# A change to a kernel

A Trainium2 kernel in Tile. Each change is traced through the code before it is run; then its result is given, and at the end why.

## The inputs

From the reference program:

~~~python
D_MODEL = 2048
BATCH = 1
SEQ = 256
DEPTH = 1
DEC_BATCH = 8
DEC_SEQ = 8
PAST_LEN = 2048
PAGE_SIZE = 128
MIX_WIDTH = D_MODEL
M_WIDTH = MIX_WIDTH // 2
M_HEADS = 4
M_DH = M_WIDTH // M_HEADS
G_WIDTH = MIX_WIDTH // 2
G_HEADS = 4
G_DK = G_WIDTH // 2 // G_HEADS
G_DV = G_WIDTH // G_HEADS
G_LOWRANK = 16
GLA_NORMALIZER = 16.0
D_FF = 11 * D_MODEL // 4
CONV_W = 3
CHUNK = 128
EPS = 1e-6
NEG_BIG = -1e30
kernel_name = "hybrid_mlstm_gla_convffn_step"
_drawn_inputs = setup_inputs
def setup_inputs(seed: int = 0) -> dict:
    key = jax.random.key(seed)
    ks = jax.random.split(key, 32)
    n_in = sum(_in_sizes())
    nrm = jax.random.normal
    f32 = jnp.float32
    return {
        "x_prompt": nrm(ks[0], (BATCH, SEQ, D_MODEL), f32),
        "x_sample": nrm(ks[1], (DEC_BATCH, DEC_SEQ, D_MODEL), f32),
        "state_mlstm_C": 0.05 * nrm(ks[2], (DEPTH, DEC_BATCH, M_HEADS, M_DH, M_DH), f32),
        "state_mlstm_n": 0.05 * nrm(ks[3], (DEPTH, DEC_BATCH, M_HEADS, M_DH), f32),
        "state_mlstm_m": nrm(ks[4], (DEPTH, DEC_BATCH, M_HEADS), f32),
        "state_gla_S": 0.05 * nrm(ks[5], (DEPTH, DEC_BATCH, G_HEADS, G_DK, G_DV), f32),
        "state_ffn_conv": nrm(ks[6], (DEPTH, DEC_BATCH, CONV_W - 1, D_FF), f32),
        "w_in": nrm(ks[7], (DEPTH, D_MODEL, n_in), f32) * D_MODEL ** -0.5,
        "mlstm_i_bias": 0.1 * nrm(ks[8], (DEPTH, M_HEADS), f32),
        "mlstm_f_bias": 3.0 + 0.5 * nrm(ks[9], (DEPTH, M_HEADS), f32),
        "gla_alpha_up": nrm(ks[10], (DEPTH, G_LOWRANK, G_HEADS * G_DK), f32) * G_LOWRANK ** -0.5,
        "gla_alpha_bias": 0.01 * nrm(ks[11], (DEPTH, G_HEADS * G_DK), f32),
        "mlstm_head_norm_w": 1.0 + 0.05 * nrm(ks[12], (DEPTH, M_WIDTH), f32),
        "gla_head_norm_w": 1.0 + 0.05 * nrm(ks[13], (DEPTH, G_WIDTH), f32),
        "w_branch_a": nrm(ks[14], (DEPTH, M_WIDTH, D_MODEL), f32) * M_WIDTH ** -0.5,
        "w_branch_b": nrm(ks[15], (DEPTH, G_WIDTH, D_MODEL), f32) * G_WIDTH ** -0.5,
        "w_out": nrm(ks[16], (DEPTH, D_MODEL, D_MODEL), f32) * D_MODEL ** -0.5,
        "norm_mix_w": 1.0 + 0.05 * nrm(ks[17], (DEPTH, D_MODEL), f32),
        "norm_ffn_w": 1.0 + 0.05 * nrm(ks[18], (DEPTH, D_MODEL), f32),
        "ffn_w_up": nrm(ks[19], (DEPTH, D_MODEL, D_FF), f32) * D_MODEL ** -0.5,
        "ffn_w_gate": nrm(ks[20], (DEPTH, D_MODEL, D_FF), f32) * D_MODEL ** -0.5,
        "ffn_conv_w": nrm(ks[21], (DEPTH, CONV_W, D_FF), f32) * CONV_W ** -0.5,
        "ffn_conv_b": 0.01 * nrm(ks[22], (DEPTH, D_FF), f32),
        "ffn_w_down": nrm(ks[23], (DEPTH, D_FF, D_MODEL), f32) * D_FF ** -0.5,
        "final_norm_w": 1.0 + 0.05 * nrm(ks[24], (D_MODEL,), f32),
    }
def setup_inputs(seed=0):
    import zlib
    import numpy as np
    out = dict(_drawn_inputs(seed))
    spreads = {}
    factors = {'gla_alpha_bias': 8.0,
     'mlstm_head_norm_w': 3.758,
     'gla_head_norm_w': 3.235,
     'ffn_conv_b': 8.0}
    for name, (base, spread) in spreads.items():
        noise = np.random.default_rng([zlib.crc32(name.encode()), seed]).standard_normal(out[name].shape)
        drawn = base * np.exp(spread * noise) if base else spread * noise
        out[name] = __import__('jax').numpy.asarray(drawn.astype(out[name].dtype))
    for name, factor in factors.items():
        out[name] = (out[name] * factor).astype(out[name].dtype)
    return out
~~~

## The kernel

This version passes the check below. Parts that the changes do not touch are left out, as marked.

~~~python
from contextlib import ExitStack
import concourse.bass as bass
import concourse.tile as tile
from concourse import mybir
from concourse.masks import make_identity
from concourse._compat import with_exitstack
F32 = mybir.dt.float32
F32R = mybir.dt.float32r
U8 = mybir.dt.uint8
AF = mybir.ActivationFunctionType
ALU = mybir.AluOpType
PSUM = bass.MemoryType.PSUM
P = 128
DM = 2048
NK = DM // P
T = 256
B = 8
S = 8
NS = B * S
N = T + NS
H = 4
DH = 256
DK = 128
DV = 256
DFF = 5632
NF = DFF // P
EPS = 1e-6
RAW = 4
NWARM = 8
BIG = 3.0e38
C_MQ, C_MK, C_MV, C_MO = 0, 1024, 2048, 3072
C_MI, C_MF = 4096, 4100
C_GQ, C_GK, C_GV, C_GR = 4104, 4616, 5128, 6152
C_AL, C_GA, C_GB = 7176, 7192, 9240
TOK = ((0, 128), (128, 128), (256, 64))
@with_exitstack
def step_kernel(ctx: ExitStack, tc: tile.TileContext, a: dict):
    nc = tc.nc
    cp = ctx.enter_context(tc.tile_pool(name="cp", bufs=1))
    tmps = ctx.enter_context(tc.tile_pool(name="tmps", bufs=8))
    ring = ctx.enter_context(tc.tile_pool(name="ring", bufs=3))
    ps = ctx.enter_context(tc.tile_pool(name="ps", bufs=4, space=PSUM))
    def big():
        return ps.tile([P, 512], F32, tag="big", name="big")
    def mx(name="mx"):
        return ps.tile([P, 512], F32, tag="mx", name=name)
    def tmp(name):
        return tmps.tile([P, N], F32, tag="tmp", name=name)
    w_in = a["w_in"][0]
    def weights(src, kc, mc):
        raw = ring.tile([P, kc, mc * P], F32, tag="raw", name="raw", bufs=RAW)
        nc.sync.dma_start(raw, src.rearrange("(k p) c -> p k c", p=P))
        hi = ring.tile([P, kc, mc * P], F32R, tag="wh", name="wh", bufs=3)
        lo = ring.tile([P, kc, mc * P], F32R, tag="wl", name="wl", bufs=3)
        nc.scalar.activation(hi, raw, AF.Copy)
        nc.vector.tensor_tensor(lo, raw, hi.bitcast(F32), op=ALU.subtract)
        return hi, lo
    def mm3(out, wh, wl, xh, xl, first, last):
        nc.tensor.matmul(out, wh, xh, start=first, stop=False)
        nc.tensor.matmul(out, wh, xl, start=False, stop=False)
        nc.tensor.matmul(out, wl, xh, start=False, stop=last)
    def part_product(out, w, c0, k0, nk, xh, xl, parts=None):
        hi, lo = parts or weights(w[k0 * P:(k0 + 4) * P, c0:c0 + 256], 4, 2)
        for m in range(2):
            for kk in range(4):
                k = k0 + kk
                mm3(out[m][:, :N], hi[:, kk, m * P:(m + 1) * P], lo[:, kk, m * P:(m + 1) * P],
                    xh[k], xl[k], k == 0, k == nk - 1)
    def product(w, c0, rows, xh, xl):
        out = [big(), big()]
        for k0 in range(0, rows // P, 4):
            part_product(out, w, c0, k0, rows // P, xh, xl)
        return out
    ident = cp.tile([P, P], F32, name="ident")
    make_identity(nc, ident)
    ones = cp.tile([P, P], F32, name="ones")
    nc.vector.memset(ones, 1.0)
    onesr = cp.tile([P, P], F32R, name="onesr")
    nc.vector.memset(onesr.bitcast(F32), 1.0)
    epsc = cp.tile([P, 1], F32, name="epsc")
    nc.gpsimd.memset(epsc, EPS)
    onec = cp.tile([P, 1], F32, name="onec")
    nc.vector.memset(onec, 1.0)
    mhalf = cp.tile([P, 3], F32, name="mhalf")
    nc.gpsimd.memset(mhalf, -0.5)
    warm = cp.tile([P, 1], F32, name="warm")
# ... lines 87 to 90 left out
    vecT = cp.tile([P, 52], F32, name="vecT")
    cwT = cp.tile([P, 2, 88], F32, name="cwT")
    rstd_bc = cp.tile([P, N], F32, name="rstd_bc")
    ibias = cp.tile([P, 1], F32, name="ibias")
    dram = ctx.enter_context(tc.tile_pool(name="dram", bufs=1, space=bass.MemoryType.DRAM))
    xT_d = [dram.tile([P, 4, N], F32, name=f"xTd{c}") for c in range(4)]
    hH = [cp.tile([P, N], F32R, name=f"hH{k}") for k in range(NK)]
    hL = [cp.tile([P, N], F32R, name=f"hL{k}") for k in range(NK)]
    def pool(name, bufs, side=None):
        p = tc.tile_pool(name=name, bufs=bufs, side=side, reuse_waits="tile")
        return p, p.__enter__()
    mg_pool, mg = pool("mg", 1)
    def evac_scaled(dst, pt, scale):
        nc.vector.scalar_tensor_tensor(dst, pt[:, :N], scale, rstd_bc, op0=ALU.mult, op1=ALU.mult)
    with tc.tile_pool(name="st", bufs=1) as st:
        vrow = st.tile([P, 3, P], F32, name="vrow")
        nmr = st.tile([16, P], F32, name="nmr")
        nc.scalar.dma_start(nmr, a["norm_mix_w"].rearrange("o (k p) -> (o k) p", p=P))
        nmw = st.tile([P, 16], F32, name="nmw")
# ... lines 110 to 112 left out
        xn = st.tile([P, 3, DM], F32, name="xn")
        def x_load(c):
            cs = slice(c * 512, (c + 1) * 512)
            nc.sync.dma_start(xn[:, 0:2, cs], a["x_prompt"][0].rearrange("(b p) c -> p b c", p=P)[:, :, cs])
            nc.sync.dma_start(xn[0:64, 2, cs], a["x_sample"].rearrange("b t c -> (b t) c")[:, cs])
        def x_chunk(c):
            xT = st.tile([P, 4, N], F32, name=f"xT{c}")
# ... lines 120 to 132 left out
        def token_scale():
            junk = st.tile([P, DM], F32, name="junk")
            rs = st.tile([P, 3], F32, name="rs")
# ... lines 136 to 141 left out
            for j, (t0, tn) in enumerate(TOK):
                lh = st.tile([P, P], F32, name=f"lh{j}")
# ... lines 144 to 148 left out
        def first(c0, c):
            return weights(w_in[4 * c * P:4 * (c + 1) * P, c0:c0 + 256], 4, 2)
# ... lines 151 to 166 left out
        gq, gk = (mg.tile([P, 2, N], F32, tag=t, name=t) for t in ("gq", "gk"))
# ... lines 168 to 191 left out
    def cw(j, c):
        return cwT[:, j // 2, (j % 2) * 44 + c:(j % 2) * 44 + c + 1]
    rows_d = dram.tile([4, 456], F32, name="rows")
    hn_d = [dram.tile([P, N], F32, name=f"hn{i}") for i in range(16)]
    with tc.tile_pool(name="mc", bufs=1, reuse_waits="tile") as mc, \
            tc.tile_pool(name="wk", bufs=2, reuse_waits="tile") as wk:
        def w320(name):
            return wk.tile([P, N], F32, tag="w320", name=name, bufs=8)
        def srows(t):
            return t.rearrange("p (q y) -> p q y", q=4)[:, :, 0:16].rearrange("p q (g t) -> p g q t", t=S)
        segmask = mg.tile([P, N], F32, name="segmask")
        nc.gpsimd.memset(segmask, 1.0)
# ... lines 204 to 207 left out
        pmask = mc.tile([P, 448], F32, name="pmask")
        nc.gpsimd.memset(pmask, 0.0)
        for c0 in (0, 256):
            nc.gpsimd.affine_select(pmask[:, c0:c0 + 128], pmask[:, c0:c0 + 128], pattern=[[1, 128]],
                                    compare_op=ALU.is_ge, fill=BIG, base=0, channel_multiplier=-1)
        sm = pmask[0:64, 384:448]
        nc.gpsimd.affine_select(sm, sm, pattern=[[1, 64]], compare_op=ALU.is_ge, fill=BIG, base=0,
                                channel_multiplier=-1)
        sm3 = sm.rearrange("p (b t) -> p b t", t=S)
        nc.gpsimd.affine_select(sm3, sm3, pattern=[[-S, B], [0, S]], compare_op=ALU.is_ge, fill=BIG, base=0,
                                channel_multiplier=1)
        nc.gpsimd.affine_select(sm3, sm3, pattern=[[S, B], [0, S]], compare_op=ALU.is_ge, fill=BIG, base=S - 1,
                                channel_multiplier=-1)
        i16 = mc.tile([P, 16], F32, name="i16")
        nc.gpsimd.memset(i16, 1.0)
        nc.gpsimd.affine_select(i16, i16, pattern=[[-S, 16]], compare_op=ALU.is_ge, fill=0.0, base=0,
                                channel_multiplier=1)
        nc.gpsimd.affine_select(i16, i16, pattern=[[S, 16]], compare_op=ALU.is_ge, fill=0.0, base=S - 1,
                                channel_multiplier=-1)
        nc.gpsimd.tensor_tensor(i16[:, 0:8], i16[:, 0:8], i16[:, 8:16], op=ALU.add)
        bm = mc.tile([P, 4], F32, name="bm")
        nc.gpsimd.tensor_tensor(bm, i16[:, 0:4], i16[:, 4:8], op=ALU.add)
        qz = mc.tile([P, 2, 272], F32, name="qz")
        nc.gpsimd.memset(qz, 0.0)
        qzv = qz.rearrange("p d (g x) -> p d g x", x=136)[:, :, :, 0:128].rearrange("p d g (q y) -> p d g q y", y=32)
        lvl = {}
        lvl_f = mg.tile([P, 64], F32, name="lvl_f")
        for h in (64, 32, 16, 8, 4, 2, 1):
            nb = 64 // h
            lv3 = lvl_f.rearrange("p (b t) -> p b t", t=h)
            nc.gpsimd.memset(lvl_f, 1.0)
            nc.gpsimd.affine_select(lv3, lv3, pattern=[[-2 * h, nb], [0, h]], compare_op=ALU.is_ge, fill=0.0,
                                    base=0, channel_multiplier=1)
            nc.gpsimd.affine_select(lv3, lv3, pattern=[[2 * h, nb], [0, h]], compare_op=ALU.is_ge, fill=0.0,
                                    base=h - 1, channel_multiplier=-1)
            m8 = mg.tile([P, 2, 64], U8, name=f"lvl{h}")
            nc.gpsimd.tensor_copy(m8[:, 0], lvl_f)
            nc.gpsimd.tensor_copy(m8[:, 1], lvl_f)
            lvl[h] = m8
        dg8 = mg.tile([P, 2, P], U8, name="dg8")
        nc.gpsimd.tensor_copy(dg8[:, 0], ident)
        nc.gpsimd.tensor_copy(dg8[:, 1], ident)
        alup = mc.tile([P, 512], F32R, name="alup")
        galS = mc.tile([P, N], F32R, name="galS")
        alur = wk.tile([P, 512], F32, tag="AT", name="alur")
# ... lines 253 to 259 left out
        mp9 = mc.tile([4, 9], F32, name="mp9")
# ... lines 261 to 264 left out
        n0T = mc.tile([P, 2, 32], F32, name="n0T")
# ... lines 266 to 269 left out
        graw = ring.tile([P, NK, 24], F32, tag="raw", name="graw", bufs=RAW)
# ... lines 271 to 274 left out
        for k0 in range(0, NK, 8):
            raw = graw[:, k0:k0 + 8]
            hi = ring.tile([P, 8, P], F32R, tag="wh", name="wh", bufs=3)
            lo = ring.tile([P, 8, P], F32R, tag="wl", name="wl", bufs=3)
# ... lines 279 to 287 left out
        galT = mg.tile([P, N], F32, name="galT")
# ... lines 289 to 297 left out
        gb5 = mg.tile([P, 5, N], F32, name="gb5")
# ... lines 299 to 320 left out
        gw = mc.tile([96, N], F32, name="gw")
# ... lines 322 to 328 left out
        R1 = wk.tile([P, 512], F32, tag="AT", name="R1")[0:4, 0:456]
# ... lines 330 to 342 left out
        me = mc.tile([4, 9], F32, name="me")
        nc.vector.tensor_copy(me[:, 0:1], mr[:, T - 1:T])
        nc.vector.tensor_copy(me[:, 1:9].unsqueeze(2), mrs[:, :, S - 1:S])
        nc.gpsimd.dma_start(a["o_m_p"][0].rearrange("o h -> h o"), me[:, 0:1])
        nc.gpsimd.dma_start(a["o_m_s"][0].rearrange("b h -> h b"), me[:, 1:9])
        dr = R1[:, N + 64:N + 72]
        nc.vector.tensor_tensor(dr.unsqueeze(2), mp9[:, 1:9].unsqueeze(2), M4s[:, :, S - 1:S], op=ALU.subtract)
        nc.scalar.activation(dr, dr, AF.Exp)
        we = w320("we")[0:4]
        nc.vector.tensor_tensor(we[:, 0:T], gw[0:4, 0:T], M4[:, T - 1:T].broadcast_to([4, T]), op=ALU.subtract)
        nc.vector.tensor_tensor(we[:, T:].rearrange("p (b t) -> p b t", t=S),
                                gw[0:4, T:].rearrange("p (b t) -> p b t", t=S),
                                M4s[:, :, S - 1:S].broadcast_to([4, B, S]), op=ALU.subtract)
        nc.scalar.activation(gw[32:36, 0:T], we[:, 0:T], AF.Exp)
        nc.scalar.activation(R1[:, N + 72:N + 136], we[:, T:], AF.Exp)
        pc = mx("mx6")
        for j, (t0, tn) in enumerate(TOK):
            nc.tensor.transpose(pc[:tn, j * 96:(j + 1) * 96], gw[:, t0:t0 + tn], ident[0:96, 0:96])
        nc.tensor.transpose(pc[:, 384:388], rp, ident[0:4, 0:4])
        cols = mc.tile([P, 3, 96], F32, name="cols")
        nc.vector.tensor_copy(cols[:, 0:2], pc[:, 0:192].rearrange("p (j c) -> p j c", j=2))
        nc.vector.tensor_copy(cols[0:64, 2], pc[0:64, 192:288])
        nc.vector.tensor_copy(cols[:, 2, 64:68], pc[:, 384:388])
        nc.gpsimd.dma_start(rows_d, R1)
        nT = mc.tile([P, 2, 36], F32, name="nT")
        asp = mc.tile([P, 2, P], F32R, name="asp")
        nc.gpsimd.memset(asp.bitcast(F32), 0.0)
        vH, vL, vs = (mc.tile([P, 2, 264], F32R, name=t)[:, :, 0:258] for t in ("vH", "vL", "vs"))
        for t, one in ((vH, 1.0), (vL, 0.0), (vs[0:64], 1.0), (vs[64:128], 0.0)):
            nc.gpsimd.memset(t[:, :, 256:258].bitcast(F32), one)
        def proj2(tag, c0, scale):
            t = (wk if tag == "v" else mg).tile([P, 2, N], F32, tag=tag, name=tag, bufs=1)
            for m, pt in enumerate(product(w_in, c0, DM, hH, hL)):
                evac_scaled(t[:, m], pt, scale)
            return t
        def proj1(dst, c0, scale):
            pt = big()
            for k0 in (0, 8):
                hi, lo = weights(w_in[k0 * P:(k0 + 8) * P, c0:c0 + P], 8, 1)
                for kk in range(8):
                    k = k0 + kk
                    mm3(pt[:, :N], hi[:, kk], lo[:, kk], hH[k], hL[k], k == 0, k == NK - 1)
            evac_scaled(dst, pt, scale)
        def quads(name):
            t = w320(name)[:, 0:256]
            return t, t.rearrange("p (g r x) -> p g r x", g=2, r=4)
        def tok4(t):
            return t.rearrange("p (g x) -> p g x", g=2).unsqueeze(2).broadcast_to([P, 2, 4, 32])
        def natural(src):
            pa = mx("mx7")
            for j in range(2):
                for m in range(2):
                    nc.tensor.transpose(pa[:, j * 256 + m * P:j * 256 + (m + 1) * P], src[:, m, j * P:(j + 1) * P], ident)
            return pa
        def values(v):
            pb = mx("mx8")
            for m in range(2):
                vr, vr4 = quads("vr")
                nc.gpsimd.tensor_copy(vr4, tok4(v[:, m, T:]))
                for g in range(2):
                    nc.tensor.transpose(pb[:, g * 256 + m * P:g * 256 + (m + 1) * P], vr[:, g * P:(g + 1) * P], ident)
            pa = natural(v)
            pav = pa.rearrange("p (j e) -> p j e", j=2)
            nc.scalar.activation(vH[:, :, 0:256], pav, AF.Copy)
            nc.vector.tensor_tensor(vL[:, :, 0:256], pav, vH[:, :, 0:256].bitcast(F32), op=ALU.subtract)
            pbv = pb.rearrange("p (g e) -> p g e", g=2)
            nc.scalar.activation(vs[:, :, 0:256], pbv, AF.Copy)
            nc.vector.tensor_tensor(vs[64:128, :, 0:256], pbv[64:128], vs[64:128, :, 0:256].bitcast(F32), op=ALU.subtract)
            return vH, vL
        def sample_values(pi, A, w):
            for g in range(2):
                Ag = A[32 * g:32 * g + 32, 32 * g:32 * g + 32].rearrange("p (q t) -> p q t", t=S)
                def quad(r):
                    return asp[32 * r:32 * r + 32, g].rearrange("p (q y) -> p q y", q=4)[:, :, 8 * g:8 * g + 8]
                for r in (g, g + 2):
                    nc.scalar.activation(quad(r), Ag, AF.Copy)
                for r in (1 - g, 3 - g):
                    nc.vector.tensor_tensor(quad(r), Ag, quad(g).bitcast(F32), op=ALU.subtract)
            for g in range(2):
                nc.tensor.matmul(pi[:, 0:w], asp[:, g], vs[:, g, 0:w], start=False, stop=(g == 1))
        def numerators(name, A, vn, w):
            vH, vL = vn
            AH = wk.tile([P, 384], F32R, tag="AH", name="AH", bufs=1)
            AL = wk.tile([P, 384], F32R, tag="AL", name="AL", bufs=1)
            nc.scalar.activation(AH, A[:, 0:384], AF.Copy)
            nc.vector.tensor_tensor(AL, A[:, 0:384], AH.bitcast(F32), op=ALU.subtract)
            for blocks in (((0, 0),), ((0, P), (1, T))):
                po = mx(name)
                terms = [(x[:, c:c + P], v[:, j, 0:w]) for j, c in blocks for x, v in ((AH, vH), (AH, vL), (AL, vH))]
                for i, (x, v) in enumerate(terms):
                    nc.tensor.matmul(po[:, 0:w], x, v, start=(i == 0), stop=(i == len(terms) - 1))
                yield po
        def normed(po, wcols, i0, floor=None):
            sc = wk.tile([P, 3, 4], F32, tag="sc", name="sc")
# ... lines 437 to 442 left out
            for j in range(3):
                sq = w320("sq")[:, 0:256]
                nc.scalar.activation(sq, po[j][:, 0:256], AF.Square, accum_out=sc[:, j, 0:1],
                                     **(dict(scale=sc[:, j, 1:2]) if floor else {}))
            nc.vector.tensor_scalar(ss, ss, 1.0 / 256, EPS, op0=ALU.mult, op1=ALU.add)
            nc.gpsimd.tensor_tensor(ss, ss, mhalf, op=ALU.pow)
            if floor:
                nc.vector.tensor_tensor(ss, ss, rr, op=ALU.mult)
            hs = wk.tile([P, 3, 256], F32, tag="hs", name="hs", bufs=1)
            for j in range(3):
                if j < 2:
                    nc.scalar.activation(hs[:, j], po[j][:, 0:256], AF.Copy, scale=sc[:, j, 0:1])
                else:
                    nc.vector.tensor_scalar(hs[:, j], po[j][:, 0:256], sc[:, j, 0:1], None, op0=ALU.mult)
            for m in range(2):
                pt = mx("mx9")
                for j in range(3):
                    nc.tensor.transpose(pt[:, j * P:(j + 1) * P], hs[:, j, m * P:(m + 1) * P], ident)
                hn = w320("hn")
                nc.vector.tensor_scalar(hn[:, 0:T], pt[:, 0:T], wcols[:, m:m + 1], None, op0=ALU.mult)
# ... lines 463 to 465 left out
        def outer(out, kn, vn, w):
            for j in range(2):
                for i, (k_, v_) in enumerate(((kn[0], vn[0]), (kn[0], vn[1]), (kn[1], vn[0]))):
                    nc.tensor.matmul(out, k_[:, j], v_[:, j, 0:w], start=(i == 0 and j == 0), stop=(i == 2 and j == 1))
        def stacked(src, w):
            ks = wk.tile([P, 512], F32R, tag="ks", name="ks", bufs=1)
            nc.scalar.activation(ks[:, 0:w], src, AF.Copy)
            for r in (32, 96):
                nc.vector.tensor_tensor(ks[r:r + 32, 0:w], src[r:r + 32], ks[r:r + 32, 0:w].bitcast(F32), op=ALU.subtract)
            return ks[:, 0:w].bitcast(F32)
        def inter(qs, state, w):
            nd = qs.shape[1]
            for d in range(nd):
                nc.vector.tensor_copy(qzv[:, d, :, :, 0:S], qs[:, d].rearrange("p (g q t) -> p g q t", g=2, q=4))
            pi = mx("mxi")
            for g in range(2):
                for d in range(nd):
                    for r in range(4):
                        c0 = (4 * g + r) * 32
                        nc.tensor.matmul(pi[32 * r:32 * r + 32, 0:w], qz[:, d, c0:c0 + 32], state(4 * g + r, d),
                                         start=(g == 0 and d == 0), stop=False)
            return pi
        def gla_head(h, q, k, v):
            st0 = wk.tile([P, B, DV + 4], F32, tag="state", name="S0", bufs=3)[:, :, 0:DV]
            nc.sync.dma_start(st0, a["state_gla_S"][0, :, h].rearrange("b d e -> d b e"))
            vn = values(v)
            b = gb[h]
            AT = wk.tile([P, 512], F32, tag="AT", name="AT")
# ... lines 494 to 496 left out
            pr = wk.tile([P, 2, N], F32R, tag="kH", name="pr", bufs=1).rearrange("p d n -> p (d n)")[:, 0:480].bitcast(F32)
# ... lines 498 to 504 left out
            prH, prL = (wk.tile([P, 2, N], F32R, tag=t, name="pr" + t, bufs=1).rearrange("p d n -> p (d n)")[:, 0:480]
# ... lines 506 to 522 left out
                def view(t):
                    return t[:, :w].rearrange("p (b x t) -> p b x t", x=2, t=hh)
# ... lines 525 to 554 left out
            qe = wk.tile([P, 1, 64], F32, tag="qe", name="qe", bufs=1)
# ... lines 556 to 560 left out
            kd = w320("kd")
            nc.vector.tensor_tensor(kd[:, 0:T], b[:, T - 1:T].broadcast_to([P, T]), b[:, 0:T], op=ALU.subtract)
            nc.vector.tensor_tensor(kd[:, T:].rearrange("p (b t) -> p b t", t=S),
                                    bs[:, :, S - 1:S].broadcast_to([P, B, S]), bs, op=ALU.subtract)
            nc.scalar.activation(kd, kd, AF.Exp, scale=1.0 / 16)
            nc.vector.tensor_tensor(kd[:, 0:T], kd[:, 0:T], k[:, 0:T], op=ALU.mult)
            kr, kr4 = quads("kr")
            nc.vector.tensor_tensor(kr4, tok4(kd[:, T:]), tok4(k[:, T:]), op=ALU.mult)
            ebe = wk.tile([P, B], F32, tag="ebe", name="ebe")
            nc.scalar.activation(ebe.unsqueeze(2), bs[:, :, S - 1:S], AF.Exp, scale=1.0 / 16)
            pk = mx("mx14")
            for j in range(2):
                nc.tensor.transpose(pk[:, j * P:(j + 1) * P], kd[:, j * P:(j + 1) * P], ident)
                nc.tensor.transpose(pk[:, T + j * P:T + (j + 1) * P], kr[:, j * P:(j + 1) * P], ident)
            kH, kL = (wk.tile([P, 2, 256], F32R, tag=t, name=t, bufs=1)[:, :, 0:P] for t in ("knH", "knL"))
            pkv = pk[:, 0:256].rearrange("p (j d) -> p j d", j=2)
            nc.scalar.activation(kH, pkv, AF.Copy)
            nc.vector.tensor_tensor(kL, pkv, kH.bitcast(F32), op=ALU.subtract)
            ks = stacked(pk[:, 256:512], 256)
            pS = mx("mx15")
            outer(pS[:, 0:256], (kH, kL), vn, 256)
            sp = wk.tile([P, 512], F32, tag="AT", name="sp")
            nc.scalar.copy(sp[:, 0:256], pS[:, 0:256])
            nc.gpsimd.dma_start(a["o_S_p"][0, 0, h], sp[:, 0:256])
            for b0 in range(0, B, 4):
                km = wk.tile([P, 512], F32R, tag="km", name="km")
                kmv = km.rearrange("p (b d) -> p b d", b=4)
                nc.vector.tensor_tensor(kmv, ks[:, 32 * b0:32 * b0 + P].unsqueeze(1).broadcast_to([P, 4, P]),
                                        bm.unsqueeze(2).broadcast_to([P, 4, P]), op=ALU.mult)
                for i in range(0, 4, 2):
                    pS = mx("mx16")
                    for ii in range(2):
                        nc.tensor.matmul(pS[:, ii * 256:(ii + 1) * 256], kmv[:, i + ii], vs[:, b0 // 4, 0:256],
                                         start=True, stop=True)
                    for ii in range(2):
                        bb = b0 + i + ii
                        nc.vector.scalar_tensor_tensor(st0[:, bb], st0[:, bb], ebe[:, bb:bb + 1],
                                                       pS[:, ii * 256:(ii + 1) * 256], op0=ALU.mult, op1=ALU.add)
            nc.gpsimd.dma_start(a["o_S_s"][0, :, h].rearrange("b d e -> d b e"), st0)
        def mlstm_head(h, q, k, v):
            c0t = []
            for half in range(2):
                t = wk.tile([P, 4, 2, DH + 4], F32, tag="state", name="C0", bufs=3)
                for bb in range(4):
                    nc.sync.dma_start(t[:, bb, :, 0:DH], a["state_mlstm_C"][0, half * 4 + bb, h].rearrange("(c p) e -> p c e", p=P))
                c0t.append(t)
            vn = values(v)
            pa = natural(k)
            kH, kL = (wk.tile([P, 2, 256], F32R, tag=t, name=t, bufs=1) for t in ("knH", "knL"))
            for j in range(2):
                paj, wj = pa[:, j * 256:(j + 1) * 256], cols[:, j, 32 + h:33 + h]
                nc.scalar.activation(kH[:, j], paj, AF.Copy, scale=wj)
                nc.vector.scalar_tensor_tensor(kL[:, j], paj, wj, kH[:, j].bitcast(F32), op0=ALU.mult, op1=ALU.subtract)
            qp, kp = ([wk.tile([P, 2, N], F32R, tag=t + i, name=t + i, bufs=1) for i in "HL"] for t in ("q", "k"))
            for parts, t in ((qp, q), (kp, k)):
                nc.scalar.activation(parts[0], t, AF.Copy)
                nc.vector.tensor_tensor(parts[1], t, parts[0].bitcast(F32), op=ALU.subtract)
            bc = wk.tile([P, 456], F32, tag="bc", name="bc", bufs=1)
            nc.gpsimd.dma_start(bc, rows_d[h:h + 1].broadcast_to([P, 456]))
            D = wk.tile([P, 512], F32, tag="AT", name="D")
            nc.vector.scalar_tensor_tensor(D[:, 0:T], bc[:, 0:T], cols[:, 0, h:h + 1], pmask[:, 0:T],
# ... lines 622 to 624 left out
            nc.vector.scalar_tensor_tensor(D[0:64, 384:448], bc[0:64, T:N], cols[0:64, 2, h:h + 1],
                                           pmask[0:64, 384:448], op0=ALU.subtract, op1=ALU.max)
            nc.scalar.activation(D[:, 0:384], D[:, 0:384], AF.Exp, scale=-1.0)
            nc.scalar.activation(D[0:64, 384:448], D[0:64, 384:448], AF.Exp, scale=-1.0)
            qi = wk.tile([P, 2, 64], F32, tag="qi", name="qi", bufs=1)
            nc.vector.tensor_tensor(qi, q[:, :, T:], bc[:, N:N + 64].unsqueeze(1).broadcast_to([P, 2, 64]), op=ALU.mult)
            dec = wk.tile([P, B], F32, tag="dec", name="dec")
            nc.vector.tensor_copy(dec, bc[:, N + 64:N + 72])
            n0h = n0T.rearrange("p d (b h) -> p d b h", h=H)[:, :, :, h]
            for half in range(2):
                for c in (DH, DH + 1):
                    nc.gpsimd.tensor_copy(c0t[half][:, :, :, c], n0h[:, :, 4 * half:4 * half + 4].rearrange("p d b -> p b d"))
            n1 = nT[:, :, 4:36].rearrange("p d (b h) -> p d b h", h=H)[:, :, :, h]
            nc.vector.tensor_tensor(n1, n0h, dec.unsqueeze(1).broadcast_to([P, 2, B]), op=ALU.mult)
            pk = mx("mx14")
            for d in range(2):
                kr, kr4 = quads("kr")
                nc.vector.tensor_tensor(kr4, tok4(k[:, d, T:]), tok4(bc[:, N + 72:N + 136]), op=ALU.mult)
                for g in range(2):
                    nc.tensor.transpose(pk[:, g * 256 + d * P:g * 256 + (d + 1) * P], kr[:, g * P:(g + 1) * P], ident)
                ksum = wk.tile([P, B], F32, tag="ksum", name="ksum")
                nc.vector.tensor_reduce(ksum.rearrange("p (g b) -> p g b", g=2),
                                        kr4[:, :, 0].rearrange("p g (b t) -> p g b t", t=S),
                                        axis=mybir.AxisListType.X, op=ALU.add)
                nc.vector.tensor_tensor(n1[:, d], n1[:, d], ksum, op=ALU.add)
            ks = stacked(pk, 512)
            pi = inter(qi, lambda b, d: c0t[b // 4][:, b % 4, d, 0:DH + 2], DH + 2)
            pS = mx("mx18")
            for d in range(2):
                for i, (kx, qx) in enumerate(((kp[0], qp[0]), (kp[0], qp[1]), (kp[1], qp[0]))):
                    end = d == 1 and i == 2
                    nc.tensor.matmul(pS[:, 0:T], kx[:, d, 0:P], qx[:, d, 0:T], start=(d == 0 and i == 0), stop=False)
                    nc.tensor.matmul(pS[0:64, 384:448], kx[:, d, T:N], qx[:, d, T:N], start=False, stop=False)
                    nc.tensor.matmul(pS[:, T:384], kx[:, d, P:T], qx[:, d, P:T], start=False, stop=end)
            nc.vector.tensor_tensor(D[:, 0:384], D[:, 0:384], pS[:, 0:384], op=ALU.mult)
            nc.vector.tensor_tensor(D[0:64, 384:448], D[0:64, 384:448], pS[0:64, 384:448], op=ALU.mult)
            sample_values(pi, D[0:64, 384:448], DH + 2)
            normed(list(numerators("mx21", D, vn, DH + 2)) + [pi], mhw[:, 2 * h:2 * h + 2], 2 * h,
                   lambda j: cols[:, j, 64 + h:65 + h])
            co = wk.tile([P, 512], F32, tag="AT", name="co")
            for d in range(2):
                pC = mx("mx22")
                outer(pC[:, 0:258], [t[:, :, d * P:(d + 1) * P] for t in (kH, kL)], vn, 258)
                nc.scalar.copy(co[:, d * 256:(d + 1) * 256], pC[:, 0:256])
                nc.scalar.copy(nT[:, d, h:h + 1], pC[:, 256:257])
            nc.gpsimd.dma_start(a["o_C_p"][0, 0, h].rearrange("(c p) e -> p c e", p=P),
                                co.rearrange("p (c e) -> p c e", c=2))
            for b0 in range(0, B, 2):
                km = wk.tile([P, 512], F32R, tag="km", name="km")
                kmv = km.rearrange("p (b d) -> p b d", b=2)
                nc.vector.tensor_tensor(kmv,
                                        ks[:, 256 * (b0 // 4):256 * (b0 // 4) + 256].unsqueeze(1).broadcast_to([P, 2, DH]),
                                        bm[:, b0 % 4:b0 % 4 + 2].unsqueeze(2).broadcast_to([P, 2, DH]), op=ALU.mult)
                for i in range(2):
                    bb = b0 + i
                    pC = mx("mx24")
                    for d in range(2):
                        nc.tensor.matmul(pC[:, d * 256:(d + 1) * 256], kmv[:, i, d * P:(d + 1) * P],
                                         vs[:, b0 // 4, 0:256], start=True, stop=True)
                    cf = c0t[bb // 4][:, bb % 4, :, 0:DH]
                    nc.vector.scalar_tensor_tensor(cf, cf, dec[:, bb:bb + 1], pC.rearrange("p (c e) -> p c e", c=2),
                                                   op0=ALU.mult, op1=ALU.add)
                    nc.gpsimd.dma_start(a["o_C_s"][0, bb, h].rearrange("(c p) e -> p c e", p=P), cf)
        for h in range(H):
            if h == 2:
                gq, gk = (mg.tile([P, 2, N], F32, tag=t, name=t) for t in ("gq", "gk"))
# ... lines 691 to 695 left out
            mq = proj2("q", C_MQ + 256 * h, 1.0)
            mk = proj2("k", C_MK + 256 * h, DH ** -0.5)
            mv = proj2("v", C_MV + 256 * h, 1.0)
            mlstm_head(h, mq, mk, mv)
        pN = mx("mx23")
        for d in range(2):
            nc.tensor.transpose(pN[0:36, d * P:(d + 1) * P], nT[:, d], ident)
        nout = w320("nout")[0:36, 0:DH]
        nc.vector.tensor_copy(nout, pN[0:36, 0:256])
        nc.gpsimd.dma_start(a["o_n_p"][0, 0], nout[0:4])
# ... lines 706 to 708 left out
    for i, tag in enumerate(("gq", "gk", "q", "k"), 8):
        y2 = mg.tile([P, 2, N], F32R, tag=tag, name=f"y{i}", bufs=1)
        yH[i], yL[i] = y2[:, 0], y2[:, 1]
    for i in (12, 13, 14, 15, 0, 1, 2, 3, 4, 5, 6, 7):
        yH[i] = yp.tile([P, N], F32R, name=f"yH{i}")
        yL[i] = yp.tile([P, N], F32R, name=f"yL{i}")
    def split(dH, dL, src):
        nc.scalar.activation(dH, src, AF.Copy)
        nc.vector.tensor_tensor(dL, src, dH.bitcast(F32), op=ALU.subtract)
    for br, c0 in ((1, C_GR), (0, C_MO)):
        for j in range(4):
            for m, pt in enumerate(product(w_in, c0 + 256 * j, DM, hH, hL)):
                i = br * 8 + 2 * j + m
                g = tmps.tile([P, N], F32, tag="gg", name="g", bufs=2)
# ... lines 723 to 727 left out
                hn = tmps.tile([P, N], F32, tag="hn", name="hn", bufs=2)
# ... lines 729 to 732 left out
    mH = [mp.tile([P, N], F32R, name=f"mH{i}") for i in range(16)]
    mL = [mp.tile([P, N], F32R, name=f"mL{i}") for i in range(16)]
# ... lines 735 to 754 left out
    x2 = [xp.tile([P, N], F32, name=f"x2_{k}") for k in range(NK)]
    for k in range(NK):
        nc.gpsimd.dma_start(x2[k], xT_d[k // 4][:, k % 4])
    rstd2 = xp.tile([P, N], F32, name="rstd2")
    sacc = xp.tile([P, N], F32, name="sacc")
# ... lines 760 to 775 left out
    nc.scalar.activation(rstd2, rstd2, AF.Exp, scale=-0.5)
    m_pool.__exit__(None, None, None)
    f_pool, fp = pool("fp", 1)
    conv0 = fp.tile([P, 704], F32, name="conv0")
    conv1 = fp.tile([P, 18, NF], F32, name="conv1")
    c0src = a["state_ffn_conv"][0].rearrange("b j (c p) -> (b j c) p", p=P)
    with tc.tile_pool(name="c0", bufs=2, side="right", reuse_waits="tile") as c0p:
        for i in range(6):
            r0, rn = i * P, min(P, 704 - i * P)
            cr = c0p.tile([P, P], F32, tag="cr", name="cr")
# ... lines 786 to 793 left out
    yn = yo.tile([P, 3, DM], F32, name="yn")
    rs = yo.tile([P, 3], F32, name="rsf")
    nc.gpsimd.memset(rs, 1.0)
    sacc = yo.tile([P, N], F32, name="saccf")
    pf = mx("mx27")
    wu, wg, wd = a["ffn_w_up"][0], a["ffn_w_gate"][0], a["ffn_w_down"][0]
    LU = T + 2 + B * (S + 2)
    for p0 in range(0, NF, 8):
        pn = min(8, NF - p0)
        aH, aL = [], []
        for c0 in range(p0, p0 + pn, 2):
            gel = []
            for m, pt in enumerate(product(wu, c0 * P, DM, hH, hL)):
                c = c0 + m
                u = tp.tile([P, LU], F32, tag="u", name="u")
# ... lines 809 to 816 left out
                uc = tp.tile([P, LU], F32, tag="uc", name="uc")
# ... lines 818 to 823 left out
            for m, pt in enumerate(product(wg, c0 * P, DM, hH, hL)):
# ... lines 825 to 830 left out
                xh = ap.tile([P, N], F32R, tag="aH", name="aH")
                xl = ap.tile([P, N], F32R, tag="aL", name="aL")
# ... lines 833 to 835 left out
        if p0 + pn == NF:
            cv = conv1.rearrange("p r c -> p (r c)")
            for i in range(7):
# ... lines 839 to 841 left out
                ct = tp.tile([P, P], F32, tag="ct", name="ct")
# ... lines 843 to 887 left out
TCKW = dict(schedule_with_timeline_sim=True)
_INS = ["x_prompt", "x_sample", "state_mlstm_C", "state_mlstm_n", "state_mlstm_m", "state_gla_S",
# ... lines 890 to 893 left out
_OUTS = [("o_y_p", (1, T, DM)), ("o_y_s", (B, S, DM)),
# ... lines 895 to 898 left out
def kernel(**inputs):
# ... lines 900 to 904 left out
    for name in _INS:
        arrays["in_" + name] = np.ascontiguousarray(inputs[name])
        a[name] = nc.dram_tensor("in_" + name, arrays["in_" + name].shape, F32, kind="ExternalInput").ap()
    for name, shape in _OUTS:
        a[name] = nc.dram_tensor(name, shape, F32, kind="ExternalOutput").ap()
# ... lines 910 to 914 left out
~~~

## The check

Each version is built for the chip and then run in the instruction-level simulator with its race detector on. The run must end, and the outputs must be finite and agree with the reference within bounds. A version can fail by a data race, a semaphore race, a deadlock, NaN or inf, wrong values, a read of memory that it has not written, or a refusal by the build. The simulator fills memory that was never written with NaN and refuses most reads of bytes that still belong to an earlier tile. Tile gives a tile its slot at its first write; tiles of one tag take their slots in the order in which the code first writes them, while other ready work may be reordered; a deadlock over slots is found when the kernel is built.

## Change 1, to the kernel above

~~~diff
--- before.py
+++ after.py
@@ -218,15 +218,20 @@
                                 channel_multiplier=1)
         nc.gpsimd.affine_select(sm3, sm3, pattern=[[S, B], [0, S]], compare_op=ALU.is_ge, fill=BIG, base=S - 1,
                                 channel_multiplier=-1)
-        i16 = mc.tile([P, 16], F32, name="i16")
-        nc.gpsimd.memset(i16, 1.0)
-        nc.gpsimd.affine_select(i16, i16, pattern=[[-S, 16]], compare_op=ALU.is_ge, fill=0.0, base=0,
-                                channel_multiplier=1)
-        nc.gpsimd.affine_select(i16, i16, pattern=[[S, 16]], compare_op=ALU.is_ge, fill=0.0, base=S - 1,
-                                channel_multiplier=-1)
-        nc.gpsimd.tensor_tensor(i16[:, 0:8], i16[:, 0:8], i16[:, 8:16], op=ALU.add)
-        bm = mc.tile([P, 4], F32, name="bm")
-        nc.gpsimd.tensor_tensor(bm, i16[:, 0:4], i16[:, 4:8], op=ALU.add)
+        part = mc.tile([P, 4], F32, name="part")
+        sel = mc.tile([P, 5], F32, name="sel")
+        p16 = mc.tile([P, 16], F32, name="p16")
+        nc.vector.tensor_reduce(p16, ident.rearrange("p (c t) -> p c t", t=S), axis=mybir.AxisListType.X, op=ALU.add)
+        nc.vector.tensor_reduce(part, p16.rearrange("p (q r) -> p r q", q=4), axis=mybir.AxisListType.X, op=ALU.add)
+        nc.vector.tensor_tensor(sel[:, 4:5], part[:, 0:1], part[:, 2:3], op=ALU.add)
+        nc.vector.tensor_tensor(sel[:, 2:3], sel[:, 4:5], part[:, 1:2], op=ALU.subtract)
+        nc.vector.tensor_tensor(sel[:, 0:1], part[:, 0:1], part[:, 1:2], op=ALU.add)
+        nc.vector.tensor_tensor(sel[:, 0:1], sel[:, 0:1], part[:, 2:3], op=ALU.subtract)
+        nc.vector.tensor_copy(sel[:, 1:2], part[:, 2:3])
+        nc.vector.tensor_copy(sel[:, 3:4], part[:, 1:2])
+        put = mc.tile([64, 2, P], F32, name="put")
+        nc.vector.tensor_copy(put.rearrange("p g (q r t) -> p (g q) r t", q=4, r=4),
+                              ident[0:64, 0:64].rearrange("p (b t) -> p b t", t=S).unsqueeze(2).broadcast_to([64, B, 4, S]))
         qz = mc.tile([P, 2, 272], F32, name="qz")
         nc.gpsimd.memset(qz, 0.0)
         qzv = qz.rearrange("p d (g x) -> p d g x", x=136)[:, :, :, 0:128].rearrange("p d g (q y) -> p d g q y", y=32)
@@ -365,11 +370,13 @@
         nc.vector.tensor_copy(cols[:, 2, 64:68], pc[:, 384:388])
         nc.gpsimd.dma_start(rows_d, R1)
         nT = mc.tile([P, 2, 36], F32, name="nT")
-        asp = mc.tile([P, 2, P], F32R, name="asp")
+        asp = mc.tile([P, 272], F32R, name="asp")
         nc.gpsimd.memset(asp.bitcast(F32), 0.0)
+        aspv = asp.rearrange("p (g x) -> p g x", x=136)[:, :, 0:128].rearrange("p g (q y) -> p g q y", y=32)[:, :, :, 0:S]
         vH, vL, vs = (mc.tile([P, 2, 264], F32R, name=t)[:, :, 0:258] for t in ("vH", "vL", "vs"))
-        for t, one in ((vH, 1.0), (vL, 0.0), (vs[0:64], 1.0), (vs[64:128], 0.0)):
+        for t, one in ((vH, 1.0), (vL, 0.0)):
             nc.gpsimd.memset(t[:, :, 256:258].bitcast(F32), one)
+        nc.vector.tensor_copy(vs[:, :, 256:258], sel[:, 4:5].unsqueeze(2).broadcast_to([P, 2, 2]))
         def proj2(tag, c0, scale):
             t = (wk if tag == "v" else mg).tile([P, 2, N], F32, tag=tag, name=tag, bufs=1)
             for m, pt in enumerate(product(w_in, c0, DM, hH, hL)):
@@ -385,9 +392,12 @@
             evac_scaled(dst, pt, scale)
         def quads(name):
             t = w320(name)[:, 0:256]
-            return t, t.rearrange("p (g r x) -> p g r x", g=2, r=4)
+            return t, t.rearrange("p (b r x) -> p b r x", b=B, r=4)
         def tok4(t):
-            return t.rearrange("p (g x) -> p g x", g=2).unsqueeze(2).broadcast_to([P, 2, 4, 32])
+            return t.rearrange("p (b x) -> p b x", x=S).unsqueeze(2).broadcast_to([P, B, 4, S])
+        def stack(dst, src, c):
+            nc.scalar.activation(dst, src, AF.Copy, scale=sel[:, c:c + 1])
+            nc.vector.scalar_tensor_tensor(dst, src, sel[:, c + 1:c + 2], dst.bitcast(F32), op0=ALU.mult, op1=ALU.add)
         def natural(src):
             pa = mx("mx7")
             for j in range(2):
@@ -406,20 +416,16 @@
             nc.scalar.activation(vH[:, :, 0:256], pav, AF.Copy)
             nc.vector.tensor_tensor(vL[:, :, 0:256], pav, vH[:, :, 0:256].bitcast(F32), op=ALU.subtract)
             pbv = pb.rearrange("p (g e) -> p g e", g=2)
-            nc.scalar.activation(vs[:, :, 0:256], pbv, AF.Copy)
-            nc.vector.tensor_tensor(vs[64:128, :, 0:256], pbv[64:128], vs[64:128, :, 0:256].bitcast(F32), op=ALU.subtract)
+            stack(vs[:, :, 0:256], pbv, 2)
             return vH, vL
         def sample_values(pi, A, w):
+            pe = mx("mx30")
             for g in range(2):
-                Ag = A[32 * g:32 * g + 32, 32 * g:32 * g + 32].rearrange("p (q t) -> p q t", t=S)
-                def quad(r):
-                    return asp[32 * r:32 * r + 32, g].rearrange("p (q y) -> p q y", q=4)[:, :, 8 * g:8 * g + 8]
-                for r in (g, g + 2):
-                    nc.scalar.activation(quad(r), Ag, AF.Copy)
-                for r in (1 - g, 3 - g):
-                    nc.vector.tensor_tensor(quad(r), Ag, quad(g).bitcast(F32), op=ALU.subtract)
+                nc.tensor.matmul(pe[:, 32 * g:32 * g + 32], put[:, g], A[:, 32 * g:32 * g + 32], start=True, stop=True)
             for g in range(2):
-                nc.tensor.matmul(pi[:, 0:w], asp[:, g], vs[:, g, 0:w], start=False, stop=(g == 1))
+                stack(aspv[:, g], pe[:, 32 * g:32 * g + 32].rearrange("p (q t) -> p q t", q=4), 0)
+            for g in range(2):
+                nc.tensor.matmul(pi[:, 0:w], asp[:, g * P:(g + 1) * P], vs[:, g, 0:w], start=False, stop=(g == 1))
         def numerators(name, A, vn, w):
             vH, vL = vn
             AH = wk.tile([P, 384], F32R, tag="AH", name="AH", bufs=1)
@@ -469,10 +475,8 @@
                     nc.tensor.matmul(out, k_[:, j], v_[:, j, 0:w], start=(i == 0 and j == 0), stop=(i == 2 and j == 1))
         def stacked(src, w):
             ks = wk.tile([P, 512], F32R, tag="ks", name="ks", bufs=1)
-            nc.scalar.activation(ks[:, 0:w], src, AF.Copy)
-            for r in (32, 96):
-                nc.vector.tensor_tensor(ks[r:r + 32, 0:w], src[r:r + 32], ks[r:r + 32, 0:w].bitcast(F32), op=ALU.subtract)
-            return ks[:, 0:w].bitcast(F32)
+            stack(ks[:, 0:w], src, 0)
+            return ks
         def inter(qs, state, w):
             nd = qs.shape[1]
             for d in range(nd):
@@ -582,20 +586,15 @@
             sp = wk.tile([P, 512], F32, tag="AT", name="sp")
             nc.scalar.copy(sp[:, 0:256], pS[:, 0:256])
             nc.gpsimd.dma_start(a["o_S_p"][0, 0, h], sp[:, 0:256])
-            for b0 in range(0, B, 4):
-                km = wk.tile([P, 512], F32R, tag="km", name="km")
-                kmv = km.rearrange("p (b d) -> p b d", b=4)
-                nc.vector.tensor_tensor(kmv, ks[:, 32 * b0:32 * b0 + P].unsqueeze(1).broadcast_to([P, 4, P]),
-                                        bm.unsqueeze(2).broadcast_to([P, 4, P]), op=ALU.mult)
-                for i in range(0, 4, 2):
-                    pS = mx("mx16")
-                    for ii in range(2):
-                        nc.tensor.matmul(pS[:, ii * 256:(ii + 1) * 256], kmv[:, i + ii], vs[:, b0 // 4, 0:256],
-                                         start=True, stop=True)
-                    for ii in range(2):
-                        bb = b0 + i + ii
-                        nc.vector.scalar_tensor_tensor(st0[:, bb], st0[:, bb], ebe[:, bb:bb + 1],
-                                                       pS[:, ii * 256:(ii + 1) * 256], op0=ALU.mult, op1=ALU.add)
+            for b0 in range(0, B, 2):
+                pS = [mx("mx16"), mx("mx16")]
+                for i in range(2):
+                    g, r = b0 // 4, slice(32 * ((b0 + i) % 4), 32 * ((b0 + i) % 4) + 32)
+                    nc.tensor.matmul(pS[i][:, 0:256], ks[r, g * P:(g + 1) * P], vs[r, g, 0:256], start=True, stop=True)
+                for i in range(2):
+                    bb = b0 + i
+                    nc.vector.scalar_tensor_tensor(st0[:, bb], st0[:, bb], ebe[:, bb:bb + 1], pS[i][:, 0:256],
+                                                   op0=ALU.mult, op1=ALU.add)
             nc.gpsimd.dma_start(a["o_S_s"][0, :, h].rearrange("b d e -> d b e"), st0)
         def mlstm_head(h, q, k, v):
             c0t = []
@@ -643,9 +642,7 @@
                 for g in range(2):
                     nc.tensor.transpose(pk[:, g * 256 + d * P:g * 256 + (d + 1) * P], kr[:, g * P:(g + 1) * P], ident)
                 ksum = wk.tile([P, B], F32, tag="ksum", name="ksum")
-                nc.vector.tensor_reduce(ksum.rearrange("p (g b) -> p g b", g=2),
-                                        kr4[:, :, 0].rearrange("p g (b t) -> p g b t", t=S),
-                                        axis=mybir.AxisListType.X, op=ALU.add)
+                nc.vector.tensor_reduce(ksum, kr4[:, :, 0], axis=mybir.AxisListType.X, op=ALU.add)
                 nc.vector.tensor_tensor(n1[:, d], n1[:, d], ksum, op=ALU.add)
             ks = stacked(pk, 512)
             pi = inter(qi, lambda b, d: c0t[b // 4][:, b % 4, d, 0:DH + 2], DH + 2)
@@ -670,19 +667,16 @@
             nc.gpsimd.dma_start(a["o_C_p"][0, 0, h].rearrange("(c p) e -> p c e", p=P),
                                 co.rearrange("p (c e) -> p c e", c=2))
             for b0 in range(0, B, 2):
-                km = wk.tile([P, 512], F32R, tag="km", name="km")
-                kmv = km.rearrange("p (b d) -> p b d", b=2)
-                nc.vector.tensor_tensor(kmv,
-                                        ks[:, 256 * (b0 // 4):256 * (b0 // 4) + 256].unsqueeze(1).broadcast_to([P, 2, DH]),
-                                        bm[:, b0 % 4:b0 % 4 + 2].unsqueeze(2).broadcast_to([P, 2, DH]), op=ALU.mult)
+                pC = [mx("mx24"), mx("mx24")]
+                for d in range(2):
+                    for i in range(2):
+                        g, r = b0 // 4, slice(32 * ((b0 + i) % 4), 32 * ((b0 + i) % 4) + 32)
+                        nc.tensor.matmul(pC[i][:, d * 256:(d + 1) * 256], ks[r, g * 256 + d * P:g * 256 + (d + 1) * P],
+                                         vs[r, g, 0:256], start=True, stop=True)
                 for i in range(2):
                     bb = b0 + i
-                    pC = mx("mx24")
-                    for d in range(2):
-                        nc.tensor.matmul(pC[:, d * 256:(d + 1) * 256], kmv[:, i, d * P:(d + 1) * P],
-                                         vs[:, b0 // 4, 0:256], start=True, stop=True)
                     cf = c0t[bb // 4][:, bb % 4, :, 0:DH]
-                    nc.vector.scalar_tensor_tensor(cf, cf, dec[:, bb:bb + 1], pC.rearrange("p (c e) -> p c e", c=2),
+                    nc.vector.scalar_tensor_tensor(cf, cf, dec[:, bb:bb + 1], pC[i].rearrange("p (c e) -> p c e", c=2),
                                                    op0=ALU.mult, op1=ALU.add)
                     nc.gpsimd.dma_start(a["o_C_s"][0, bb, h].rearrange("(c p) e -> p c e", p=P), cf)
         for h in range(H):
~~~

### Trace

1. Hunks in order.
- H1: removes `i16`, `bm`. Adds `part` [128,4], `sel` [128,5], `p16` [128,16], `put` [64,2,128] in `mc`, all written on VectorE from `ident`.
- H2: `asp` becomes [128,272] with view `aspv`. `vs[:, :, 256:258]` (F32R) is now copied from `sel[:, 4:5]`.
- H3: `quads`/`tok4` change to layout (b, r, t). New `stack`: ScalarE copy with pointer scale, then VectorE `scalar_tensor_tensor` in place.
- H4: `values` calls `stack(..., 2)`. `sample_values` takes a new `mx` tile `pe`, two fp32 matmuls with K=64, two `stack(..., 0)`, and a new `asp` slice.
- H5: `stacked` uses `stack` and returns the F32R tile.
- H6: GLA state update: `km` removed, two `mx16` tiles per trip, K=32 matmuls at partitions 0/32/64/96.
- H7: `ksum` reduce on `kr4[:, :, 0]`.
- H8: mLSTM state update: as H6, with two `mx24` tiles.

2. Selector values. `p16[p, c]` is 1 for c = p//8. The view `"p (q r) -> p r q"` with q=4 reduced along X gives `part[p, r]` = 1 for r = (p//8)%4. By r = 0,1,2,3:
- sel4 = part0+part2 = 1,0,1,0
- sel2 = sel4−part1 = 1,−1,1,0
- sel0 = part0+part1−part2 = 1,1,−1,0
- sel1 = part2 = 0,0,1,0
- sel3 = part1 = 0,1,0,0

All five columns are written before any read, and sel4 precedes sel2. `ident` is written by `make_identity` at the top.

3. What does `stack` leave? With H the F32R-rounded x and L = x−H: `dst = round(x·sel[c])`, then `dst = x·sel[c+1] + dst`.
- c=0 (keys, A): r0 H; r1 H; r2 −H+x = L; r3 0.
- c=2 (values): r0 H; r1 −H+x = L; r2 H; r3 0.

The contraction over r gives HH + HL + LH, the three terms of `mm3`. LL is dropped. The ones column is 1,0,1,0, so A against it gives H+L. The pairing is consistent. The operands: `src` is PSUM (`pb`, `pk`, `pe`), `dst.bitcast(F32)` and the scalar are SBUF starting at partition 0. The Trainium skill, "PSUM — Partial Sum Buffer", allows VectorE one tensor input from PSUM, and exactly one is given.

4. Layout after the transposes. `quads` column = b·32 + r·8 + t. `vr[:, g*P:(g+1)*P]` holds b = 4g..4g+3, so the transposed partition is (b%4)·32 + r·8 + t. Then (p//8)%4 = r, matching step 2. For b=0 the rows are 0..31 of g=0; for b=5 rows 32..63 of g=1; for b=7 rows 96..127 of g=1. All printed callers of `tok4` pass 64 sample columns, giving [128,8,4,8], the shape of `kr4` and `vr4`. `kr4[:, :, 0]` is [128,8,8] and reduces over t to `ksum` [128,8], indexed by b as `n1` needs.

5. `put` and `pe`. `put[p, g, q*32+r*8+t] = ident[p, (4g+q)*8+t]`; shapes are [64,8,4,8] on both sides, three free dims. Then `pe[m, 32g+n] = A[(4g+q)*8+t, 32g+n]` for m = (q,r,t), over all 128 partitions. Does the contraction read unwritten rows of A? In `mlstm_head`, `D[0:64, 384:448]` is written whole by the `scalar_tensor_tensor`, and the product with `pS[0:64, 384:448]` covers it whole. `put[:, g]` and `A` both start at partition 0 with K=64. The second `start=True` clears bits only; columns 0:32 keep their data. `stack` reads exactly columns 0:64. The GLA call to `sample_values` is in left-out lines.

6. Does `aspv` place queries where `pi` expects them? `aspv[:, g, q, t]` is column 136g + 32q + t.
- g=0: columns 0..7, 32..39, 64..71, 96..103, inside `asp[:, 0:128]`.
- g=1: columns 136..143, 168.., 200.., 232..239, inside `asp[:, 128:256]` at local 8 + 32q + t.

So the output row is 32q + 8g + t, as in the removed `[:, :, 8 * g:8 * g + 8]`. In `inter`, `qz[:, d, c0:c0+32]` with c0 = (4g+r)·32 places g=1 data at 136+32r, local 8: the same rows. Other columns stay 0 from the memset. In `mlstm_head`, key sequence q against another query sequence is zero, because `pmask` holds BIG there and `Exp(scale=-1.0)` gives 0. The mapping holds.

7. Does `pe` disturb the open group in `pi`? `pi` has `stop=False` and later `start=False`. `pe` is another live `mx` tile of 512 fp32, hence another bank, and its `start=True` clears only its own bank's bits. `pi` accumulates correctly.

8. Slots of tag `mx`, bufs=4, in `mlstm_head`. Write order from `pk` to the end of `normed`: `pk`, `pi`, `pS`(mx18), `pe`, `po0`, `po1`, `pt`, `pt`. `pk` frees after `stack` into `ks`. `pS` frees after the two multiplies into D. `pe` frees after the two `stack` calls. At `po0` the holders can be `pk`, `pi`, `pS`, `pe`; `pk`'s readers need only the `ks` slot, whose previous tile is read by the previous head's matmuls, which are written earlier. At `po1`, `pS` or `pe` frees without needing any later tile. At `pt`, the readers of `pi`, `po0`, `po1` write `hs` and need no `mx` slot. For mx24: trip b0=0 takes two tiles, released by the updates of bb 0,1; b0=2 takes two more; b0=6 likewise. Each release needs only SBUF tiles already held. mx16 is the same. No cycle appears in the printed lines. Lines 494 to 560 of `gla_head` are left out and not counted.

9. H6 indices. b0=0: g=0, rows 0:32 and 32:64; b0=2: rows 64:96, 96:128; b0=6: g=1, rows 64:96, 96:128. `pk[:, T + j*P]` holds group j as [tokens, dk], so `ks[r, g*P:(g+1)*P]` is [32,128] within the written 256 columns. The output is [128,256], written then read at `[:, 0:256]`. In H8, `pk` column g·256 + d·128 matches `ks[r, g*256 + d*P ...]`, and `pC[i]` is written in both halves before the 512-wide read.

10. Row tiles and banks. The PSUM page named in step 3 warns that different row tiles writing one bank at once collide. H8's PE order for b0=0 is (d0,rows 0→pC0), (d0,rows 32→pC1), (d1,rows 0→pC0), (d1,rows 32→pC1). Each bank sees one row tile. Neighbours across trips: a bank reused by another row tile is first released by its VectorE reader, which waits for the earlier matmuls to complete. `pe`'s two matmuls share one K=64 tile. No collision follows.

11. Operand legality. The Trainium skill, "TensorE: Matmul & The Clock Gate", lists tile positions 0/32/64/96 taken from the start partitions; `ks[r]` and `vs[r]` share `r`. Whether F32R operands may be row-tiled at K=32, partition 96 included, the Trainium skill does not say. `ks` and `asp` are last written as F32R by the VectorE op, and `vs[:, :, 256:258]` by an F32R copy of exact 0/1.

12. Removals and space. `km` (2×2 KiB) goes; `put` adds 1 KiB, the rest under 200 bytes, so SBUF use falls. Waits tied to `km` are replaced by direct reads of `ks` and `vs`, which Tile tracks. Any use of `bm` or `i16` in left-out lines cannot be seen.

13. Forecast. No fault follows from the printed lines. The riskiest new access is the row-tiled matmul into PSUM, closed by `pC = [mx("mx24"), mx("mx24")]` and `pS = [mx("mx16"), mx("mx16")]`. The remaining risk is a build refusal of F32R K=32 operands at partition 96, then a slot cycle from `pe` in the unseen GLA lines. A pass is expected.

Verdict before the run: it passes the check (chance of passing: 73 in 100).

### Result

The version passed the check. It also gave the right result on a Trainium2 chip.

## Why change 1 passed

A near version failed with a data race:

~~~text
PsumBankConflict: PSUM bank conflict (core 0): PE WRITE(mx16_1207) and the earlier PE WRITE(mx16_1207) both use PSUM bank 0, partitions 0-31, and nothing orders them: the earlier instruction is PE instruction #784 and engine PE is only synchronized with PE instructions through #753. PSUM collision: two Tensor Engine matmuls from different row tiles (stationary operands at SBUF partitions 0 and 32, tiling mode 32x128) write the same PSUM bank quadrant (partitions 0-127 and 0-127) without ordering. The PE array runs different row tiles of one tiling mode concurrently; on trn2 this is NRT error 1004 (PSUM_COLLISION) at 4 or more fp32 columns per matmul and silently wrong sums at 1-2 columns.
[cut]
~~~

From that version to this one:

~~~diff
--- before.py
+++ after.py
@@ -587,14 +587,12 @@
             nc.scalar.copy(sp[:, 0:256], pS[:, 0:256])
             nc.gpsimd.dma_start(a["o_S_p"][0, 0, h], sp[:, 0:256])
-            for g in range(2):
+            for b0 in range(0, B, 2):
                 pS = [mx("mx16"), mx("mx16")]
-                for q in (0, 2, 1, 3):
-                    r = slice(32 * q, 32 * q + 32)
-                    nc.tensor.matmul(pS[q // 2][:, (q % 2) * 256:(q % 2) * 256 + 256], ks[r, g * P:(g + 1) * P], vs[r, g, 0:256],
-                                     start=True, stop=True)
-                for q in range(4):
-                    bb = 4 * g + q
-                    nc.vector.scalar_tensor_tensor(st0[:, bb], st0[:, bb], ebe[:, bb:bb + 1],
-                                                   pS[q // 2][:, (q % 2) * 256:(q % 2) * 256 + 256],
+                for i in range(2):
+                    g, r = b0 // 4, slice(32 * ((b0 + i) % 4), 32 * ((b0 + i) % 4) + 32)
+                    nc.tensor.matmul(pS[i][:, 0:256], ks[r, g * P:(g + 1) * P], vs[r, g, 0:256], start=True, stop=True)
+                for i in range(2):
+                    bb = b0 + i
+                    nc.vector.scalar_tensor_tensor(st0[:, bb], st0[:, bb], ebe[:, bb:bb + 1], pS[i][:, 0:256],
                                                    op0=ALU.mult, op1=ALU.add)
             nc.gpsimd.dma_start(a["o_S_s"][0, :, h].rearrange("b d e -> d b e"), st0)
~~~

The change was most exposed in the new K=32 state-update matmuls, whose operands `ks[r, ...]` and `vs[r, ...]` start at partitions 0, 32, 64 and 96. The deciding rule comes from the Trainium skill, "PSUM — Partial Sum Buffer": different row tiles must not write one bank at the same time, even at disjoint columns. The message states the same rule.

The near version wrote `pS[q // 2][:, (q % 2) * 256:...]`. Thus q=0 (partition 0) and q=1 (partition 32) shared `pS[0]`, the pair of start partitions that the message names for `mx16_1207`. By the same index q=2 and q=3 shared `pS[1]`. The order `(0, 2, 1, 3)` put one matmul between them but no wait. With 256 columns per matmul, the message's error 1004 case applies; no chip run of the near version is shown.

This version writes `pS[i][:, 0:256]`: two live tiles, two banks, one row tile each. A bank changes row tile only after its readers release the slot. In `mlstm_head` both halves of `pC[i]` use the same `r`, which depends on `b0 + i` and not on `d`. The kernel before the change also put two matmuls in one `mx16` bank, protected by K=128 operands starting at partition 0.

The trace in hindsight. Step 10 decided it: one row tile per bank, with reuse gated by the bank's readers.

The result settles the doubts of steps 11 and 13: F32R operands at K=32, partition 96 included, build and gave the right result on the chip, and `pe` closes no slot cycle in `gla_head`. It also settles step 12's doubt about uses of `bm` or `i16`.

Steps resting on left-out lines: step 5 for the GLA call to `sample_values`; step 8 for the GLA slot count and for the readers of `pi`, `po0` and `po1` in the unprinted part of `normed`.

To carry over. When a change replaces masked K=128 matmuls by K=32 matmuls sliced at partitions 0/32/64/96, list for each PSUM tile the start partitions of the operands that write it. Two different starts in one tiling mode that write the same PSUM bank quadrant collide even at disjoint columns, unless a wait or an explicit drain lies between them.
